# A change to a kernel

A Trainium2 kernel in raw Bass. Each change is traced through the code before it is run; then its result is given, and at the end why.

## The inputs

From the reference program:

~~~python
D_MODEL = 2048
BATCH = 1
SEQ = 256
DEPTH = 2
CHUNK = 64
Q_BLOCK = 128
FOX_HEAD_DIM = 128
FOX_HEADS = D_MODEL // (2 * FOX_HEAD_DIM)
FOX_WIDTH = FOX_HEADS * FOX_HEAD_DIM
CONV_CHANNELS = D_MODEL - FOX_WIDTH
CONV_WIDTH = 31
IN0_WIDTH = 3 * FOX_WIDTH + FOX_HEADS + 2 * CONV_CHANNELS
GDN_HEAD_DIM = 128
GDN_QK_HEADS = D_MODEL // GDN_HEAD_DIM
GDN_V_HEADS = 2 * GDN_QK_HEADS
GDN_QK_WIDTH = GDN_QK_HEADS * GDN_HEAD_DIM
GDN_V_WIDTH = GDN_V_HEADS * GDN_HEAD_DIM
GDN_QKV_WIDTH = 2 * GDN_QK_WIDTH + GDN_V_WIDTH
SHORT_CONV = 4
IN1_WIDTH = GDN_QKV_WIDTH + GDN_V_WIDTH + 2 * GDN_V_HEADS
D_FF = -(-8 * D_MODEL // (3 * 256)) * 256
N_EVEN = (DEPTH + 1) // 2
N_ODD = DEPTH // 2
NORM_EPS = 1e-6
kernel_name = "hybrid_fox_conformer_gdn_trunk"
~~~

The reference program's inputs, by name, type and shape:

~~~text
x: float32 [1, 256, 2048]
norm_mix0: float32 [1, 2048]
w_in0: float32 [1, 2048, 5128]
fgate_bias0: float32 [1, 8]
conv_w0: float32 [1, 31, 1024]
conv_b0: float32 [1, 1024]
conv_ln_g0: float32 [1, 1024]
conv_ln_b0: float32 [1, 1024]
w_out0: float32 [1, 2048, 2048]
norm_mix1: float32 [1, 2048]
w_in1: float32 [1, 2048, 12352]
short_conv1: float32 [1, 4, 8192]
a_log1: float32 [1, 32]
dt_bias1: float32 [1, 32]
o_norm1: float32 [1, 128]
w_out1: float32 [1, 4096, 2048]
norm_ffn: float32 [2, 2048]
w_gate: float32 [2, 2048, 5632]
w_up: float32 [2, 2048, 5632]
w_down: float32 [2, 5632, 2048]
final_norm: float32 [2048]
~~~

## The kernel

This version passes the check below. Parts that the changes do not touch are left out, as marked.

~~~python
import math
from contextlib import ExitStack
import concourse.bass as bass
from concourse import mybir
F32 = mybir.dt.float32
F32R = mybir.dt.float32r
BF16 = mybir.dt.bfloat16
ALU = mybir.AluOpType
ACT = mybir.ActivationFunctionType
AX = mybir.AxisListType
P = 128
T = 256
TT = T // P
D = 2048
KT = D // P
GW = 512
GM = GW // P
NCH = 4
# ... lines 19 to 21 left out
HEADS0 = 8
CONV_W = 31
CT = 8
F_COL = 3 * 1024
GLU_COL = F_COL + HEADS0
QK_HEADS = 16
V_HEADS = 32
# ... lines 29 to 33 left out
G_MIX0, G_MIX1, G_FFN0, G_FFN1, G_FINAL = 0, 16, 32, 48, 64
CB, LG, LB, ON, NVEC = 80, 88, 96, 104, 105
NORM_COL = (G_MIX0, G_FFN0, G_MIX1, G_FFN1, G_FINAL)
class Group:
    def __init__(self, w, col, rhs, kind, kc=4, row=0, step=0, at=0, norm=None, k0=0):
        self.w, self.col, self.rhs, self.kind = w, col, rhs, kind
        self.kc, self.row, self.step, self.at, self.norm, self.k0 = kc, row, step, at, norm, k0
class Segment:
    def __init__(self, name, n, groups, deltanet=False, unrolled=False):
        self.name, self.n, self.groups, self.unrolled = name, n, groups, unrolled
# ... lines 44 to 51 left out
        self.G = s.first + len(s.groups) * i + b
# ... lines 53 to 100 left out
    at = resid = pair = scaled = conv = silu = summed = 0
    for n, s in enumerate(segs):
        s.first, s.scaled, s.conv, s.silu = at, scaled, conv, silu
# ... lines 104 to 110 left out
        s.resid, s.pair = resid, pair
# ... lines 112 to 115 left out
def trunk(nc, x, norm_mix0, w_in0, fgate_bias0, conv_w0, conv_b0, conv_ln_g0, conv_ln_b0, w_out0,
# ... lines 117 to 129 left out
    with ctx:
# ... lines 131 to 135 left out
        def sb(name, shape, dt=F32, at=None):
            size = 2 if dt == BF16 else 4
            for s in shape[1:]:
                size *= s
            if at is None:
                at = region((size + 31) // 32 * 32)
            return nc.alloc_sbuf_tensor_at(name, shape, dt, offset=base + at)
# ... lines 143 to 148 left out
        h_at = region(2 * KT * 2 * T * 4)
        hs = [sb(f"hs{p}", [P, KT, 2, T], F32R, at=h_at + p * 32768) for p in range(2)]
        r_at = region(KT * T * 4)
        xT = sb("xT", [P, KT, T], at=r_at)
        xn_at = region(8192)
        xn = sb("xn", [P, 2, 4, T], at=xn_at)
# ... lines 155 to 158 left out
        sq_acc = sb("sq_acc", [P, T])
# ... lines 160 to 162 left out
        ident = sb("ident", [P, P])
        ones = sb("ones", [P, P])
        triu = sb("triu", [P, P])
        gate_cb = sb("gate_cb", [P, TT, V_HEADS])
        vec = sb("vec", [P, NVEC])
        cw_at = region(1024)
        conv_w = sb("conv_w", [P, CONV_W, CT], at=cw_at)
        short_w = sb("short_w", [P, 4, 64])
        bias = sb("bias", [P, 72])
# ... lines 172 to 175 left out
        h1 = h_at + 32768
# ... lines 177 to 183 left out
        rsum = sb("rsum", [P, 2, TT], at=h1 + 25760)
        rinv = sb("rinv", [P, 2, TT], at=h1 + 25792)
        sp = [sb(f"sp{n}", [P, 64], at=h1 + 28672 + 256 * n) for n in range(8)]
        u_pad = sb("u_pad", [P, CT, CONV_W - 1 + T], at=h_at + 16384)
        u_sq = sb("u_sq", [P, CT, T], at=x_at)
        prod = sb("prod", [P, 2, CT - CONV_DVE, T], at=ut_at)
        conv = sb("conv", [P, CT, T], at=xn_at)
# ... lines 191 to 197 stand in the diff
        wsm = sb("wsm", [P, KT, 64], at=h1 + 16384)
        wsm_s = sb("wsm_s", [P, KT, P], F32R, at=h1 + 20480)
        nar = sb("nar", [P, GW], at=h1 + 30720)
        qk_in = sb("qk_in", [P, 2, SQ, T], at=h_at)
        ys = sb("ys", [P, SQ, T], at=h_at + 4096)
        vs = sb("vs", [P, SV, T], at=h_at + 8192)
        vb = sb("vb", [P, SV, TT, P], at=h_at + 8192)
# ... lines 205 to 214 left out
        I = sb("I", [P, SV, 3, P], at=h_at + 53248)
# ... lines 216 to 229 left out
        ctx.enter_context(nc.sbuf_tensor("arena", [P, top[0] // 4], F32))
        acc = ctx.enter_context(nc.psum_tensor("acc", [P, GM, GW], F32))
        aux = [ctx.enter_context(nc.psum_tensor(f"aux{n}", [P, 512], F32)) for n in range(4)]
        def sem(name):
            return ctx.enter_context(nc.semaphore(name))
# ... lines 235 to 242 stand in the diff
        xn_ready, xsh_ready, xs_ready = sem("xn_ready"), sem("xsh_ready"), sem("xs_ready")
        gate_silu, h_prod, h_hi, h_ready = sem("gate_silu"), sem("h_prod"), sem("h_hi"), sem("h_ready")
        nar_mm, nar_cp = sem("nar_mm"), sem("nar_cp")
        wsm_in, wsm_hi, wsm_lo, wsm_mm = [sem(f"wsm_in{n}") for n in range(2)], sem("wsm_hi"), sem("wsm_lo"), sem("wsm_mm")
        sp_dve, sp_act = sem("sp_dve"), sem("sp_act")
        fox_pe0, fox_cp = sem("fox_pe0"), sem("fox_cp")
        glu_sig, glu_made, conv_step = sem("glu_sig"), sem("glu_made"), sem("conv_step")
        conv_start, conv_act, conv_added = sem("conv_start"), sem("conv_act"), sem("conv_added")
        ln_pe, ln_dve, ln_act = sem("ln_pe"), sem("ln_dve"), sem("ln_act")
        fx_scores, fx_turned, fx_out = sem("fx_scores"), sem("fx_turned"), sem("fx_out")
        fx_biased, fx_masked, fx_max, fx_exp = sem("fx_biased"), sem("fx_masked"), sem("fx_max"), sem("fx_exp")
        fx_recip, fx_normed, fx_copied = sem("fx_recip"), sem("fx_normed"), sem("fx_copied")
        fx_hi, fx_lo, ln_hi, ln_lo = sem("fx_hi"), sem("fx_lo"), sem("ln_hi"), sem("ln_lo")
        gg_pe, gg_dve, gg_act = sem("gg_pe"), sem("gg_dve"), sem("gg_act")
        sc_step, conv_silu = sem("sc_step"), sem("conv_silu")
        l2_act, l2_pe, l2_dve = sem("l2_act"), sem("l2_pe"), sem("l2_dve")
        gd_pe = [sem(f"gd_pe{a}") for a in range(SQ)]
        gd_dve = [sem(f"gd_dve{a}") for a in range(SQ)]
        gd_act = [sem(f"gd_act{a}") for a in range(SQ)]
        gd_pool, inv_dve, rms_o = sem("gd_pool"), sem("inv_dve"), sem("rms_o")
        rows_out, l_rows, i_rows = sem("rows_out"), sem("l_rows"), sem("i_rows")
        ld_out, ld_in, xd_out, xd_in = sem("ld_out"), sem("ld_in"), sem("xd_out"), sem("xd_in")
        pool_mark, act_mark = sem("pool_mark"), sem("act_mark")
        fg_tmp, fox_lf = sem("fg_tmp"), sem("fox_lf")
        og_saved, og_back, scaled = sem("og_saved"), sem("og_back"), sem("scaled")
# ... lines 268 to 274 stand in the diff
            return {"x": xs, "h0": hs[0], "h1": hs[1]}[g.rhs][:, g.k0:]
        def walk(eng, visit, peel_first=True):
            before = None
            for s in segs:
                last = len(s.groups) - 1
# ... lines 280 to 303 left out
        def apart(pool):
            pool.sem_inc(pool_mark, 1)
# ... lines 306 to 324 left out
        def y_bank(g, t):
            return aux[2 * g + t][:] if g < 2 else acc[:, 2 * g - 4 + t, :]
# ... lines 327 to 353 stand in the diff
                sp_e.dma_start(out[0, t * P:(t + 1) * P, :], stage[:, t]).then_inc(out_sent, 16)
            sp_e.wait_ge(out_sent, 16 * TT)
        def pool_program(pool):
            steps = [0]
            def link(ins):
                steps[0] += 1
                ins.then_inc(const_step, 1)
                pool.wait_ge(const_step, steps[0])
            def select(m, pattern, base_, mult, fill=0.0, op=ALU.is_ge):
                link(pool.affine_select(out=m, in_=m, compare_op=op, fill=fill, base=base_,
                                        pattern=pattern, channel_multiplier=mult))
            link(pool.memset(ident[:], 0.0))
            select(ident[:], [[-1, P]], 0, 1, fill=1.0, op=ALU.not_equal)
            link(pool.memset(ones[:], 1.0))
            link(pool.memset(triu[:], 1.0))
            select(triu[:], [[1, P]], 0, -1)
            for n, v in enumerate((EPS, P * EPS, TINY)):
# ... lines 371 to 376 stand in the diff
            def post(here):
                s, i, g, G = here.s, here.i, here.g, here.G
                if g.kind == "resid":
                    R = resid_no(here)
                    for m in range(GM):
# ... lines 382 to 384 left out
                        nc.gpsimd.tensor_tensor(row, row, ut[:, m], ALU.add).then_inc(resid_added, 1)
                    if g.norm is not None:
                        for m in range(GM):
                            n = 16 * g.norm + 4 * i + m
                            pool.wait_ge(resid_added, 4 * R + m + 1)
                            pool.wait_ge(sq_added, n)
                            apart(pool)
                            row = resid_row(here, m)
                            nc.gpsimd.tensor_tensor(sq_one[:], row, row, ALU.mult).then_inc(sq_made, 1)
                            pool.wait_ge(sq_made, n - 15)
                            nc.gpsimd.tensor_tensor(sq_acc[:], sq_acc[:], sq_one[:], ALU.add).then_inc(sq_added, 1)
                if g.kind == "glu_gate":
                    pool.wait_ge(glu_sig, i + 1)
                    nc.gpsimd.tensor_tensor(u_pad[:, 4 * i:4 * i + 4, CONV_W - 1:], gt[:], ut[:],
                                            ALU.mult).then_inc(glu_made, 1)
                if g.kind == "up":
# ... lines 401 to 403 left out
                    nc.gpsimd.tensor_tensor(ut[:], gt[:], ut[:], ALU.mult).then_inc(h_prod, 1)
# ... lines 405 to 414 left out
            def visit(here, before, kc):
# ... lines 416 to 420 left out
                if here.starts and g.kind == "resid" and g.norm is not None:
                    pool.wait_ge(ss_ready, g.norm)
                    pool.memset(sq_acc[:], 0.0).then_inc(sq_zeroed, 1)
                    pool.wait_ge(sq_zeroed, g.norm)
                if s.name == "down2" and s.resid < 16 and here.starts:
                    pool.wait_ge(acc_ready, 4 * s.first)
                    pool.dma_start(wsm[:], w_in1[0, :, BA_COL:BA_COL + 64]
                                   .rearrange("(k p) n -> p k n", p=P)).then_inc(wsm_in[1], 16)
# ... lines 429 to 454 left out
        def scalar_program(act):
            def split_hi(G, c, kc, h):
                if kc == 1 and h == 1:
                    return
                act.wait_ge(raw_in[c], 16 * G + 16)
                if not (isinstance(G, int) and G == 0 and c < 2):
                    if c == 1:
                        act.wait_ge(acc_ready, 4 * G)
                    else:
                        act.wait_ge(w_used, 3 * G + (c - 1 if c else 0))
                k = slice(0, min(2, kc)) if h == 0 else slice(2, kc)
                nc.scalar.activation(w_hi[:, c % 2, k], raw[:, c, k], ACT.Copy).then_inc(hi_ready, 2 if kc == 1 else 1)
            def sums(G, m):
# ... lines 468 to 470 left out
                nc.scalar.activation(tmp[:, m % 2], acc[:, m, T:2 * T], ACT.Copy).then_inc(tmp_ready, 1)
# ... lines 472 to 487 left out
            def gains(here):
                g, i = here.g, here.i
                if g.kind == "resid" and g.norm in (1, 2, 3):
                    n = 4 * g.norm + i
                    act.wait_ge(xn_ready, n + 1)
                    act_apart(act)
                    nc.scalar.activation(xs[:, bass.ds(4 * i, 4), 0, :], xn[:, 0], ACT.Copy).then_inc(xsh_ready, 1)
            def og_upper(c0, count, src):
                for c in range(c0, c0 + count):
                    k = 4 * (c % 4)
# ... lines 498 to 541 stand in the diff
                if s.name == "qkv" and i == 1 and b == 0:
                    steps[0] = fox_act(act)
                ahead = s.name == "out0b" and here.starts
# ... lines 545 to 560 left out
                for c in range(NCH):
                    def split(h):
                        if ahead and c == 0:
                            return
                        if c < NCH - 1:
# ... lines 566 to 575 stand in the diff
                        act.wait_ge(og_back, 32)
                        og_upper(2, 2, qk_old)
                    if s.name == "in1_last" and b == 5 and c in (1, 2):
                        act.wait_ge(og_old_in, 16)
                        act.wait_ge(og_ready, 4)
                        all_heads(act, gd_pe, NP * (SETS - 1) + (P_Z6 if c == 1 else P_O))
                        og_upper(3 + c, 1, og_old)
                    if c == 0 and before is not None:
# ... lines 584 to 601 stand in the diff
                    if s.name == "qkv" and c < NCH - 1:
                        conv_taps_act(act, *ADDS(12 * i + 4 * b + c))
                    if c < NCH - 1:
# ... lines 605 to 615 left out
            nc.scalar.activation(rms_c[:], acc[:, 3, 0:TT], ACT.Sqrt, bias=eps[:, 0:1], scale=1.0 / D).then_inc(y_rms, 1)
# ... lines 617 to 633 left out
        def silu_act(act, here):
# ... lines 635 to 652 left out
            src = gt if here.b in here.s.conv_of else ut
            nc.scalar.activation(dst, src[:], ACT.Silu).then_inc(conv_silu, 1)
        def norm_act(act, n):
            act.wait_ge(ss_ready, n + 1)
            nc.scalar.activation(rms[:], aux[0][:, 0:T], ACT.Sqrt, bias=eps[:, 0:1], scale=1.0 / D).then_inc(rms_ready, 1)
            nc.scalar.activation(rms_c[:], aux[0][:, T:T + TT], ACT.Sqrt, bias=eps[:, 0:1], scale=1.0 / D)\
                .then_inc(rms_ready, 1)
# ... lines 660 to 666 stand in the diff
                if (n, c) == (1, 1):
                    softplus_act(act, 0)
# ... lines 669 to 679 left out
        def small_act(act, which, n):
            act.wait_ge(wsm_in[which], 16)
            nc.scalar.activation(wsm_s[:, :, 0:n], wsm[:, :, 0:n], ACT.Copy).then_inc(wsm_hi, 1)
        def narrow_copy(act, which, n):
            act.wait_ge(nar_mm, which + 1)
            nc.scalar.activation(nar[0:2 * n], aux[2][0:2 * n, :], ACT.Copy).then_inc(nar_cp, 1)
# ... lines 686 to 690 left out
        def fox_gate_act(act):
            act.wait_ge(fox_pe0, 1)
            nc.scalar.activation(ncT[:], aux[1][0:HEADS0, 0:T], ACT.Copy, scale=-math.sqrt(P)).then_inc(fox_cp, 1)
            nc.scalar.activation(cq[:].rearrange("p t h -> p (t h)"), aux[2][:, 0:16], ACT.Copy).then_inc(fox_cp, 1)
        def fox_act(act):
# ... lines 696 to 703 left out
            def turned(n):
                for p in range(2):
                    act.wait_ge(fx_turned, 2 * n + p + 1)
                    nc.scalar.activation(pT[:, p], aux[2 * p + 1][:, 0:384], ACT.Copy).then_inc(fx_copied, 1)
            def high(n):
                for p in range(2):
                    act.wait_ge(fx_out, 2 * n + p + 1)
                    nc.scalar.activation(hs[0][:, 2 * n + p, 0, :], aux[2 * p + 1][:, 0:T], ACT.Copy).then_inc(fx_hi, 1)
            def ln_high(half):
                cs = slice(4 * half, 4 * half + 4)
                for c in range(4 * half, 4 * half + 4):
                    last = nc.scalar.activation(u_sq[:, c], conv[:, c], ACT.Silu, scale=vec[:, LG + c:LG + c + 1],
                                                bias=vec[:, LB + c:LB + c + 1])
                last.then_inc(ln_act, 1)
                act.wait_ge(ln_act, 4 + half)
                nc.scalar.activation(hs[0][:, 8 + 4 * half:12 + 4 * half, 0, :], u_sq[:, cs], ACT.Copy).then_inc(ln_hi, 1)
# ... lines 720 to 746 left out
            for t in range(TT):
                last = nc.scalar.activation(rms[:, t * P:(t + 1) * P], aux[2 * t][:, 384:512], ACT.Sqrt,
                                            bias=eps[:, 0:1], scale=1.0 / 1024)
# ... lines 750 to 858 left out
        def vector_program(dve):
# ... lines 860 to 871 left out
            def room(here, before):
# ... lines 873 to 889 left out
                elif kind.startswith("gdn"):
                    dve.wait_ge(resid_added, 4 * s.resid)
# ... lines 892 to 898 left out
            def gain_split(n, i):
                for k in range(4):
                    kt = 4 * i + k
# ... lines 902 to 904 left out
                last.then_inc(xn_ready, 1)
# ... lines 906 to 909 left out
            def post(here):
# ... lines 911 to 913 left out
                if g.kind == "resid":
                    if g.norm in (1, 2, 3):
                        dve.wait_ge(resid_added, 4 * resid_no(here) + 4)
                        dve.wait_ge(xs_ready, 4 * g.norm + here.i)
# ... lines 918 to 948 left out
            def long_conv(s, i, b, c):
                n = 4 * b + c
                if s.name == "glu" and i == 1:
                    conv_taps_dve(dve, *TAPS(n - 8))
                if s.name == "qkv":
                    n += 12 * i
                    conv_taps_dve(dve, *TAPS(n))
                    if n == 0:
# ... lines 957 to 978 stand in the diff
                if s.name == "qkv" and i == 1 and b == 0:
                    steps[0] = fox_dve(dve)
# ... lines 981 to 994 left out
                for c in range(NCH):
                    def split(h):
                        if ahead and c == 0:
                            return
                        if c < NCH - 1:
                            split_lo(G, c + 1, g.kc, h)
# ... lines 1001 to 1006 stand in the diff
                    if c < NCH - 1 or not on:
                        split(1)
                    if s.name == "in1_last" and b == 2 and c == 1:
# ... lines 1010 to 1029 stand in the diff
                    if c < NCH - 1:
                        long_conv(s, i, b, c)
                        tick(steps, WOVEN(s, i, c, 1))
                    if c < NCH - 1:
# ... lines 1034 to 1060 left out
            for m in range(GM):
                row = xT[:, 4 * i + m]
                dve.wait_ge(acc_free, 4 * here.G + m + 1)
                nc.vector.tensor_tensor(row, row, ut[:, m], ALU.add).then_inc(resid_added, 1)
            dve.wait_ge(resid_added, 4 * R + 4)
            last_rows = xT[:, 4 * i:4 * i + 4]
            nc.vector.tensor_tensor(gt[:], last_rows, last_rows, ALU.mult).then_inc(y_sq, 1)
# ... lines 1068 to 1078 left out
        def first_lower(dve, c):
            dve.wait_ge(xsh_ready, c + 1)
            nc.vector.tensor_tensor(xs[:, 4 * c:4 * c + 4, 1, :], xn[:, c % 2],
                                    xs[:, 4 * c:4 * c + 4, 0, :].bitcast(F32), ALU.subtract).then_inc(xs_ready, 1)
        def norm_dve(dve, n):
            dve.wait_ge(rms_ready, 2 * n + 2)
            nc.vector.reciprocal(rstd[:], rms[:]).then_inc(rstd_ready, 1)
            nc.vector.reciprocal(rstd_c[:], rms_c[:]).then_inc(rstd_ready, 1)
            dve.wait_ge(rstd_ready, 2 * n + 2)
# ... lines 1088 to 1094 stand in the diff
                    fox_gate_dve(dve)
            if here.s.name == "in1_first":
                if (n, c) == (0, 0):
# ... lines 1098 to 1112 left out
        def fox_gate_dve(dve):
# ... lines 1114 to 1128 left out
            nc.vector.tensor_tensor(s0, ps[:, :, 0], s0, ALU.add).then_inc(fg_tmp, 1)
            dve.wait_ge(fg_tmp, 1)
            nc.vector.tensor_tensor(s0, s0, rstd_c[:].unsqueeze(2).to_broadcast([P, TT, HEADS0]), ALU.mult).then_inc(fg_tmp, 1)
            dve.wait_ge(fg_tmp, 2)
            nc.vector.tensor_tensor(s0, s0, fb, ALU.add).then_inc(fg_tmp, 1)
# ... lines 1134 to 1136 left out
            nc.vector.tensor_scalar(logf[:], w2(ln), -1.0, None, ALU.mult).then_inc(fox_lf, 1)
# ... lines 1138 to 1150 left out
        def gates_dve1(dve):
            z, az, e, u, ln, d, m, r = (t[:] for t in sp)
            ps = aux[3][:, 0:256].rearrange("p (t two n) -> p t two n", t=TT, two=2)
            nc.vector.tensor_tensor(small[:], ps[:, :, 0], small[:], ALU.add).then_inc(fg_tmp, 1)
# ... lines 1155 to 1218 left out
        def fox_dve(dve):
# ... lines 1220 to 1246 left out
            def low(n):
# ... lines 1248 to 1304 left out
        def gdn_dve(dve, j):
# ... lines 1306 to 1345 left out
            for a in range(SQ):
# ... lines 1347 to 1349 left out
                for r in range(2):
                    low, high = slice(64 * r, 64 * r + 32), slice(64 * r + 32, 64 * r + 64)
# ... lines 1352 to 1355 left out
                for r in range(2):
                    low, high = slice(64 * r, 64 * r + 32), slice(64 * r + 32, 64 * r + 64)
# ... lines 1358 to 1383 left out
        def invert(dve, j):
# ... lines 1385 to 1407 left out
            def rows(m):
                return m.unsqueeze(2).to_broadcast([P, 8, 8, 8])
            def cols(m):
# ... lines 1411 to 1476 left out
        def rows_load(pool, j, src, dst, landed):
            n = SV * 3 * P
            pool.dma_start(dst[:].rearrange("p h n c -> p (h n c)"),
                           g_rows[src:src + 1, bass.ds(n * j, n)].to_broadcast([P, n])).then_inc(landed, 16)
        def gdn_pool(pool, j):
# ... lines 1482 to 1508 left out
            for half in range(2):
                pool.dma_start(Lb[64 * half:64 * half + 64, 0:1024], l_diag).then_inc(ld_in, 16)
# ... lines 1511 to 1540 left out
        def fox_pool(pool):
            for h in range(HEADS0):
                pool.wait_ge(fx_biased, h + 1)
                w = sc[:, h % 2].rearrange("p t (x c) -> p (t x) c", c=P)[:, 0:4:3, :]
                pool.affine_select(out=w, in_=w, compare_op=ALU.is_ge, fill=NEG, base=0,
# ... lines 1546 to 1573 stand in the diff
                for t in range(TT):
                    last = mm(aux[0][:, T + t:T + t + 1], sq_acc[:, t * P:(t + 1) * P], ones[:, 0:1], start=True, stop=True)
                last.then_inc(ss_ready, 1)
# ... lines 1577 to 1583 left out
            def narrow_turn(which, n):
                pe.wait_ge(nar_cp, which + 1)
                for t in range(TT):
                    o = aux[3][:, 2 * n * t:2 * n * (t + 1)]
                    mm(o, nar[0:2 * n, t * P:(t + 1) * P], ident[0:2 * n, 0:2 * n], start=True, stop=False,
                       skip_group_check=True)
                    last = mm(o[:, 0:n], nar[0:n, T + t * P:T + (t + 1) * P], ident[0:n, 0:n], start=False, stop=True,
# ... lines 1591 to 1597 stand in the diff
                for low, tokens in V_QUARTER if c < NCH - 1 else V_LAST:
                    if low:
                        pe.wait_ge(lo_ready, 8 * G + 2 * c + 2)
                    w = w_lo if low else w_hi
                    for t, k, h in ((t, k, h) for t in tokens for k in range(4) for h in range(1 if low else 2)):
# ... lines 1603 to 1612 left out
            def visit(here, before, kc_):
# ... lines 1614 to 1621 left out
                for c in range(NCH):
# ... lines 1623 to 1626 left out
                    if s.name in NORMED and here.starts:
                        pe.wait_ge(xs_ready, 4 * g.norm + c + 1)
# ... lines 1629 to 1643 left out
                    for low, rows in QUARTER if c < NCH - 1 else LAST_QUARTER:
                        if low:
                            pe.wait_ge(lo_ready, 8 * G + 2 * c + 2)
# ... lines 1647 to 1653 stand in the diff
                            end = kk == NCH * g.kc - 1
                            cols = slice(m * P, (m + 1) * P)
                            if low:
                                last = mm(acc[:, m, T:2 * T], w_lo[:, c % 2, k, cols], r[:, kk, 0], start=False,
                                          stop=end, skip_group_check=True)
                                if c == NCH - 1 and k == g.kc - 1:
                                    last.then_inc(acc_ready, 1)
                                elif c < NCH - 1 and (m, k) == (GM - 1, g.kc - 1):
                                    last.then_inc(w_used, 1)
                            else:
                                mm(acc[:, m, :], w_hi[:, c % 2, k, cols], r[:, kk], start=kk == 0, stop=end,
# ... lines 1665 to 1670 stand in the diff
                        which = int(s.name == "in1_first")
                        if here.starts:
                            narrow(which, (HEADS0, 64)[which], c)
                        if G == s.first + 1 and c == 0:
                            narrow_turn(which, (HEADS0, 64)[which])
# ... lines 1676 to 1691 left out
                if s.name == "in1_first" and n == 1:
# ... lines 1693 to 1695 left out
                    mm(aux[2][:, 0:V_HEADS], ones[:], gate_g[:, 0], start=True, stop=True).then_inc(gg_pe, 1)
# ... lines 1697 to 1716 left out
            pe.wait_ge(sq_added, 16 * 4 + 12)
# ... lines 1718 to 1923 left out
NORMED = ("glu", "gu0", "in1_first")
# ... lines 1925 to 1942 left out
N_CONST = 8
# ... lines 1944 to 1958 left out
def kernel(**inputs):
# ... lines 1960 to 1970 left out
    rows = nc.dram_tensor("g_rows", (2, V_HEADS * 3 * P), _mybir.dt.float32, kind="Internal").ap()
# ... lines 1972 to 1977 left out
~~~

## The check

Each version is built for the chip and then run in the instruction-level simulator with its race detector on. The run must end, and the outputs must be finite and agree with the reference within bounds. A version can fail by a data race, a semaphore race, a deadlock, NaN or inf, wrong values, a read of memory that it has not written, or a refusal by the build. The simulator fills memory that was never written with NaN and refuses most reads of bytes that still belong to an earlier tile.

## Change 1, to the kernel above

~~~diff
--- before.py
+++ after.py
@@ -191,7 +191,8 @@
         sc = sb("sc", [P, 2, 2, T])
         pT = sb("pT", [P, 2, 384], at=h1 + 28672)
         stage = sb("stage", [P, TT, D], at=h1)
-        sq_all = sb("sq_all", [P, KT * T], at=h1)
+        sq_sum = sb("sq_sum", [P, 4 * T], at=h_at + 8192)
+        sq_new = sb("sq_new", [P, 4 * T], at=h_at + 12288)
         xg = sb("xg", [P, KT, T], at=h1 + 16384)
         vrow = sb("vrow", [P, 5, P], at=h_at)
         brow = sb("brow", [1, 72], at=h_at + 4096)
@@ -235,8 +236,10 @@
         raw_in = [sem(f"raw_in{n}") for n in range(NCH)]
         hi_ready, lo_ready, w_used = sem("hi_ready"), sem("lo_ready"), sem("w_used")
         acc_ready, tmp_ready, acc_free = sem("acc_ready"), sem("tmp_ready"), sem("acc_free")
-        const_in, x_in, const_step, const_pe, const_cp = (sem(n) for n in
-            ("const_in", "x_in", "const_step", "const_pe", "const_cp"))
+        const_in, const_step, const_pe, const_cp = (sem(n) for n in
+            ("const_in", "const_step", "const_pe", "const_cp"))
+        x_in = [sem(f"x_in{c}") for c in range(NCH)]
+        gain_in, gain_pe, gain_cp = sem("gain_in"), sem("gain_pe"), sem("gain_cp")
         x_trans, x_copied = sem("x_trans"), sem("x_copied")
         resid_added, sq_made, sq_added = sem("resid_added"), sem("sq_made"), sem("sq_added")
         ss_ready, rms_ready, rstd_ready = sem("ss_ready"), sem("rms_ready"), sem("rstd_ready")
@@ -268,7 +271,7 @@
         og_old_in = sem("og_old_in")
         og_hi, og_ready, sq_zeroed = sem("og_hi"), sem("og_ready"), sem("sq_zeroed")
         y_pe, y_out, out_sent = sem("y_pe"), [sem(f"y_out{t}") for t in range(TT)], sem("out_sent")
-        x_half, sq_tiles, sq_tree = sem("x_half"), sem("sq_tiles"), sem("sq_tree")
+        sq_tiles, sq_tree = sem("sq_tiles"), sem("sq_tree")
         xg_made, xg_last, y_sq, y_ss, y_rms, y_rstd = (sem(n) for n in
             ("xg_made", "xg_last", "y_sq", "y_ss", "y_rms", "y_rstd"))
         def rhs_of(g):
@@ -327,27 +330,53 @@
         def GAIN_AT(s):
             return 0 if s.name in NORMED else 1
         def NORM_AT(s):
-            return 2
+            return 3 if s.first == 0 else 2
+        def norm_here(here, c):
+            if here.s.first == 0:
+                return here.G == 1 and c == 0
+            return here.starts and c == NORM_AT(here.s) and here.s.name in NORMED
+        def x_bank(k):
+            return aux[2 * (k // 4 % 2) + k % 4 // 2][:, k % 2 * T:(k % 2 + 1) * T]
         def tick(steps, n=1):
             for _ in range(n):
                 next(steps[0], None)
         def is_first(G):
             return isinstance(G, int) and G == 0
         def sync_program(sp_e):
-            for half, landed in enumerate((x_half, x_in)):
-                cols = slice(half * D // 2, (half + 1) * D // 2)
-                sp_e.dma_start(stage[:, :, cols], x[0, :, cols].rearrange("(t p) d -> p t d", p=P)).then_inc(landed, 16)
+            def load_x(c):
+                cols = slice(c * GW, (c + 1) * GW)
+                sp_e.dma_start(stage[:, :, cols], x[0, :, cols].rearrange("(t p) d -> p t d", p=P)).then_inc(x_in[c], 16)
+            def load_constants():
+                sp_e.dma_start(wsm[:, :, 0:HEADS0], w_in0[0, :, F_COL:F_COL + HEADS0]
+                               .rearrange("(k p) n -> p k n", p=P)).then_inc(wsm_in[0], 16)
+                rows = [(norm_mix1, G_MIX1, 16), (norm_ffn, G_FFN0, 32), (final_norm, G_FINAL, 16), (conv_b0, CB, 8),
+                        (conv_ln_g0, LG, 8), (conv_ln_b0, LB, 8), (o_norm1, ON, 1)]
+                for src, r, n in rows:
+                    flat = src if len(src.shape) == 1 else src.rearrange("a b -> (a b)")
+                    sp_e.dma_start(vrow[r:r + n, 0, :], flat.rearrange("(a b) -> a b", b=P)).then_inc(const_in, 16)
+                cw = conv_w0[0].rearrange("w (c p) -> (w c) p", p=P)
+                sp_e.dma_start(vrow[0:124, 1, :], cw[0:124]).then_inc(const_in, 16)
+                sp_e.dma_start(vrow[0:124, 2, :], cw[124:248]).then_inc(const_in, 16)
+                sw = short_conv1[0].rearrange("w (c p) -> (w c) p", p=P)
+                sp_e.dma_start(vrow[:, 3, :], sw[0:128]).then_inc(const_in, 16)
+                sp_e.dma_start(vrow[:, 4, :], sw[128:256]).then_inc(const_in, 16)
+                sp_e.dma_start(brow[:, 0:8], fgate_bias0).then_inc(const_in, 16)
+                sp_e.dma_start(brow[:, 8:40], a_log1).then_inc(const_in, 16)
+                sp_e.dma_start(brow[:, 40:72], dt_bias1).then_inc(const_in, 16)
             def load(here, before, kc):
                 g, G = here.g, here.G
                 w = weights[g.w]
                 for c in range(NCH):
-                    if not is_first(G):
+                    if is_first(G):
+                        load_x(c)
+                    else:
                         sp_e.wait_ge(lo_ready, 8 * G + 2 * c - 6)
                     r0 = g.row + c * g.kc * P
                     col = bass.ds(g.col + g.step * here.i, GW)
                     sp_e.dma_start(raw[:, c, 0:g.kc], w[r0:r0 + g.kc * P, col].rearrange("(k p) n -> p k n", p=P))\
                         .then_inc(raw_in[c], 16)
-            sp_e.wait_ge(x_half, 16)
+                if is_first(G):
+                    load_constants()
             walk(sp_e, load, peel_first=False)
             for t in range(TT):
                 sp_e.wait_ge(y_out[t], 4)
@@ -371,6 +400,23 @@
                 link(pool.memset(eps[:, n:n + 1], v))
             assert steps[0] == N_CONST, steps[0]
             link(pool.memset(u_pad[:, :, 0:CONV_W - 1], 0.0))
+            for c in range(NCH):
+                quarter = xT[:, 4 * c:4 * c + 4].rearrange("p k t -> p (k t)")
+                pool.wait_ge(x_copied, 2 * c + 2)
+                if c:
+                    pool.wait_ge(sq_tree, c - 1)
+                apart(pool)
+                nc.gpsimd.tensor_tensor((sq_new if c else sq_sum)[:], quarter, quarter, ALU.mult).then_inc(sq_tiles, 1)
+                if c:
+                    pool.wait_ge(sq_tiles, c + 1)
+                    apart(pool)
+                    nc.gpsimd.tensor_tensor(sq_sum[:], sq_sum[:], sq_new[:], ALU.add).then_inc(sq_tree, 1)
+            pool.wait_ge(sq_tree, 3)
+            apart(pool)
+            nc.gpsimd.tensor_tensor(sq_sum[:, 0:2 * T], sq_sum[:, 0:2 * T], sq_sum[:, 2 * T:4 * T], ALU.add).then_inc(sq_tree, 1)
+            pool.wait_ge(sq_tree, 4)
+            apart(pool)
+            nc.gpsimd.tensor_tensor(sq_acc[:], sq_sum[:, 0:T], sq_sum[:, T:2 * T], ALU.add).then_inc(sq_added, KT)
             def resid_row(here, m):
                 t0 = 4 * (here.g.at if here.s.name == "in1_last" else here.i)
                 return xT[:, bass.ds(t0 + m, 1), :].rearrange("p a t -> p (a t)")
@@ -498,44 +544,29 @@
                     dst = xs if c < 4 else hs[0]
                     a = 4 * (c % 2)
                     nc.scalar.activation(dst[:, k:k + 4, 0, :], src[:, a:a + 4], ACT.Copy).then_inc(og_hi, 1)
-            rows = [(norm_mix0, G_MIX0, 16), (norm_mix1, G_MIX1, 16), (norm_ffn, G_FFN0, 32),
-                    (final_norm, G_FINAL, 16), (conv_b0, CB, 8), (conv_ln_g0, LG, 8), (conv_ln_b0, LB, 8),
-                    (o_norm1, ON, 1)]
-            for src, r, n in rows:
-                flat = src if len(src.shape) == 1 else src.rearrange("a b -> (a b)")
-                act.dma_start(vrow[r:r + n, 0, :], flat.rearrange("(a b) -> a b", b=P)).then_inc(const_in, 16)
-            cw = conv_w0[0].rearrange("w (c p) -> (w c) p", p=P)
-            act.dma_start(vrow[0:124, 1, :], cw[0:124]).then_inc(const_in, 16)
-            act.dma_start(vrow[0:124, 2, :], cw[124:248]).then_inc(const_in, 16)
-            sw = short_conv1[0].rearrange("w (c p) -> (w c) p", p=P)
-            act.dma_start(vrow[:, 3, :], sw[0:128]).then_inc(const_in, 16)
-            act.dma_start(vrow[:, 4, :], sw[128:256]).then_inc(const_in, 16)
-            act.dma_start(brow[:, 0:8], fgate_bias0).then_inc(const_in, 16)
-            act.dma_start(brow[:, 8:40], a_log1).then_inc(const_in, 16)
-            act.dma_start(brow[:, 40:72], dt_bias1).then_inc(const_in, 16)
-            act.dma_start(wsm[:, :, 0:HEADS0], w_in0[0, :, F_COL:F_COL + HEADS0]
-                           .rearrange("(k p) n -> p k n", p=P)).then_inc(wsm_in[0], 16)
-            def x_copy(k):
-                act.wait_ge(x_trans, k // 2 + 1)
-                for h in range(2):
-                    nc.scalar.activation(xT[:, k + h], acc[:, (k // 2) % 4, h * T:(h + 1) * T], ACT.Copy)\
+            act.dma_start(vrow[G_MIX0:G_MIX0 + KT, 0, :], norm_mix0[0].rearrange("(a b) -> a b", b=P)).then_inc(gain_in, 16)
+            def x_copy(c):
+                for n in range(2):
+                    act.wait_ge(x_trans, 2 * c + n + 1)
+                    k = 4 * c + 2 * n
+                    nc.scalar.activation(xT[:, k:k + 2].rearrange("p k t -> p (k t)"), aux[2 * (c % 2) + n][:], ACT.Copy)\
                         .then_inc(x_copied, 1)
-            for k in range(0, 8, 2):
-                x_copy(k)
-            act.wait_ge(const_pe, 6)
-            nc.scalar.activation(vec[:], aux[0][:, 0:NVEC], ACT.Copy).then_inc(const_cp, 1)
-            nc.scalar.activation(conv_w[:].rearrange("p w c -> p (w c)"), aux[1][:, 0:248], ACT.Copy).then_inc(const_cp, 1)
-            nc.scalar.activation(short_w[:].rearrange("p w c -> p (w c)"), aux[2][:, 0:256], ACT.Copy).then_inc(const_cp, 1)
-            nc.scalar.activation(bias[:], aux[3][:, 0:72], ACT.Copy).then_inc(const_cp, 1)
-            for k in range(8, KT, 2):
-                x_copy(k)
-            act.wait_ge(const_step, N_CONST)
-            for c in range(4):
+            def x_high(c):
                 act.wait_ge(xn_ready, c + 1)
                 nc.scalar.activation(xs[:, 4 * c:4 * c + 4, 0, :], xn[:, c % 2], ACT.Copy).then_inc(xsh_ready, 1)
-                if c == 1:
-                    split_hi(0, 0, 4, 0)
-                    split_hi(0, 0, 4, 1)
+            def constants():
+                act.wait_ge(const_pe, 6)
+                nc.scalar.activation(vec[:, KT:NVEC], aux[1][:, 248 + KT:248 + NVEC], ACT.Copy).then_inc(const_cp, 1)
+                nc.scalar.activation(conv_w[:].rearrange("p w c -> p (w c)"), aux[1][:, 0:248], ACT.Copy).then_inc(const_cp, 1)
+                nc.scalar.activation(short_w[:].rearrange("p w c -> p (w c)"), aux[3][:, 0:256], ACT.Copy).then_inc(const_cp, 1)
+                nc.scalar.activation(bias[:], aux[3][:, 256:328], ACT.Copy).then_inc(const_cp, 1)
+            act.wait_ge(const_step, N_CONST)
+            x_copy(0)
+            x_high(0)
+            split_hi(0, 0, 4, 0)
+            split_hi(0, 0, 4, 1)
+            x_copy(1)
+            x_high(1)
             steps = [iter(())]
             def visit(here, before, kc):
                 s, i, b, g, G = here.s, here.i, here.b, here.g, here.G
@@ -566,10 +597,19 @@
                             split_hi(G, c + 1, g.kc, h)
                         elif kc:
                             split_hi(G + 1, 0, kc, h)
+                    if is_first(G - 1) and c == 0:
+                        act.wait_ge(const_cp, 4)
                     split(0)
                     tick(steps, 2 if s.deltanet and c < NCH - 1 else 0)
                     if c < NCH - 1 or not s.deltanet:
                         split(1)
+                    if is_first(G):
+                        if c in (1, 2):
+                            x_high(c + 1)
+                        if c < 2:
+                            x_copy(c + 2)
+                        if c == 3:
+                            constants()
                     if c == 3 and before is not None and before.g.kind.startswith("gdn"):
                         silu_act(act, before)
                     if s.name == "in1_last" and b == 2 and c == 1:
@@ -584,18 +624,13 @@
                         post(before)
                     if c == GAIN_AT(s) and before is not None:
                         gains(before)
-                    if s.name == "glu" and here.starts and c == 0:
-                        for half in range(2):
-                            nc.scalar.activation(sq_all[:, half * 2048:(half + 1) * 2048],
-                                                 xT[:, 8 * half:8 * half + 8].rearrange("p k t -> p (k t)"), ACT.Square)\
-                                .then_inc(sq_tiles, 1)
                     if s is segs[-1] and isinstance(i, int) and i == s.n - 1 and c:
                         act.wait_ge(resid_added, 4 * (s.resid + c))
                         for k in range(4 * c - 4, 4 * c):
                             last = nc.scalar.activation(xg[:, k], xT[:, k], ACT.Copy, scale=vec[:, G_FINAL + k:G_FINAL + k + 1])
                         last.then_inc(xg_made, 1)
-                    if here.starts and c == NORM_AT(s) and g.norm is not None and g.kind != "resid" and s.name in NORMED:
-                        norm_act(act, g.norm)
+                    if norm_here(here, c):
+                        norm_act(act, s.groups[0].norm)
                     narrow_act(act, here, c)
                     if WOVEN(s, i, c):
                         tick(steps)
@@ -660,7 +695,7 @@
         def narrow_act(act, here, c):
             n = here.G - here.s.first
             if here.s.name == "glu":
-                if (n, c) == (0, 2):
+                if (n, c) == (0, 3):
                     small_act(act, 0, HEADS0)
                 if (n, c) == (1, 0):
                     narrow_copy(act, 0, HEADS0)
@@ -957,22 +992,25 @@
                         conv_start_dve(dve)
                     if c < NCH - 1:
                         conv_adds_dve(dve, *ADDS(n))
-            dve.wait_ge(const_step, N_CONST)
-            dve.wait_ge(const_cp, 4)
-            for c in range(4):
-                dve.wait_ge(x_copied, 4 * c + 4)
+            def x_gain(c):
                 if c >= 2:
                     dve.wait_ge(xs_ready, c - 1)
-                for k in range(4):
-                    kt = 4 * c + k
-                    last = nc.vector.tensor_scalar(xn[:, c % 2, k], xT[:, kt], vec[:, G_MIX0 + kt:G_MIX0 + kt + 1], None,
+                for k in range(4 * c, 4 * c + 4):
+                    if k % 2 == 0:
+                        dve.wait_ge(x_copied, k // 2 + 1)
+                    last = nc.vector.tensor_scalar(xn[:, c % 2, k % 4], xT[:, k], vec[:, G_MIX0 + k:G_MIX0 + k + 1], None,
                                                    ALU.mult)
                 last.then_inc(xn_ready, 1)
-                if c >= 1:
-                    first_lower(dve, c - 1)
-            first_lower(dve, 3)
+            dve.wait_ge(const_step, N_CONST)
+            dve.wait_ge(gain_pe, 1)
+            nc.vector.tensor_copy(vec[:, 0:KT], acc[:, 0, 0:KT]).then_inc(gain_cp, 1)
+            dve.wait_ge(gain_cp, 1)
+            x_gain(0)
+            first_lower(dve, 0)
+            x_gain(1)
             split_lo(0, 0, 4, 0)
             split_lo(0, 0, 4, 1)
+            first_lower(dve, 1)
             steps = [iter(())]
             def visit(here, before, kc):
                 s, i, b, g, G = here.s, here.i, here.b, here.g, here.G
@@ -1001,6 +1039,12 @@
                         elif kc:
                             split_lo(G + 1, 0, kc, h)
                     on = s.deltanet
+                    if is_first(G) and c in (1, 2):
+                        first_lower(dve, c + 1)
+                        if c == 1:
+                            x_gain(3)
+                    if is_first(G - 1) and c == 0:
+                        dve.wait_ge(const_cp, 4)
                     tick(steps, 1 if on and c < NCH - 1 else 0)
                     split(0)
                     tick(steps, 1 if on and c < NCH - 1 else 0)
@@ -1010,20 +1054,14 @@
                         og_lower(2, 2, qk_old)
                     if s.name == "in1_last" and b == 5 and c in (1, 2):
                         og_lower(3 + c, 1, og_old)
+                    if is_first(G) and c == 0:
+                        x_gain(2)
+                    if norm_here(here, c):
+                        norm_dve(dve, s.groups[0].norm)
                     if c == 0 and before is not None:
                         post(before)
                     if c == GAIN_AT(s) and before is not None and before.g.kind == "resid" and before.g.norm in (1, 2, 3):
                         gain_lower(before.g.norm, before.i)
-                    if s.name == "glu" and here.starts and c == 0:
-                        dve.wait_ge(sq_tiles, 2)
-                        for n in (2048, 1024, 512):
-                            dve.wait_ge(sq_tree, (2048, 1024, 512).index(n))
-                            nc.vector.tensor_tensor(sq_all[:, 0:n], sq_all[:, 0:n], sq_all[:, n:2 * n], ALU.add)\
-                                .then_inc(sq_tree, 1)
-                        dve.wait_ge(sq_tree, 3)
-                        nc.vector.tensor_tensor(sq_acc[:], sq_all[:, 0:T], sq_all[:, T:2 * T], ALU.add).then_inc(sq_added, KT)
-                    if here.starts and c == NORM_AT(s) and s.name in NORMED:
-                        norm_dve(dve, g.norm)
                     narrow_dve(dve, here, c)
                     if WOVEN(s, i, c):
                         tick(steps)
@@ -1088,7 +1126,7 @@
         def narrow_dve(dve, here, c):
             n = here.G - here.s.first
             if here.s.name == "glu":
-                if (n, c) == (0, 2):
+                if (n, c) == (0, 3):
                     small_lower(dve, 0, HEADS0)
                 if (n, c) == (1, 1):
                     small_dve(dve, 0, HEADS0)
@@ -1546,28 +1584,29 @@
                                    pattern=[[0, TT], [-1, P]], channel_multiplier=1).then_inc(fx_masked, 1)
         def tensor_program(pe):
             mm, tr = nc.tensor.matmul, nc.tensor.transpose
-            def x_turn(k):
-                if k >= 8:
-                    pe.wait_ge(x_copied, k - 6)
-                for h in range(2):
+            def x_turn(c):
+                pe.wait_ge(x_in[c], 16)
+                if c >= 2:
+                    pe.wait_ge(x_copied, 2 * c - 2)
+                for k in range(4 * c, 4 * c + 4):
                     for t in range(TT):
-                        last = tr(acc[:, (k // 2) % 4, h * T + t * P:h * T + (t + 1) * P],
-                                  stage[:, t, (k + h) * P:(k + h + 1) * P], ident[:])
-                last.then_inc(x_trans, 1)
+                        last = tr(x_bank(k)[:, t * P:(t + 1) * P], stage[:, t, k * P:(k + 1) * P], ident[:])
+                    if k % 2:
+                        last.then_inc(x_trans, 1)
+            def constants():
+                pe.wait_ge(const_in, 16 * 14)
+                pe.wait_ge(x_copied, 2 * NCH)
+                tr(aux[1][:, 248:248 + NVEC], vrow[0:NVEC, 0, :], ident[0:NVEC, 0:NVEC]).then_inc(const_pe, 1)
+                tr(aux[1][:, 0:124], vrow[0:124, 1, :], ident[0:124, 0:124]).then_inc(const_pe, 1)
+                tr(aux[1][:, 124:248], vrow[0:124, 2, :], ident[0:124, 0:124]).then_inc(const_pe, 1)
+                tr(aux[3][:, 0:128], vrow[:, 3, :], ident[:]).then_inc(const_pe, 1)
+                tr(aux[3][:, 128:256], vrow[:, 4, :], ident[:]).then_inc(const_pe, 1)
+                mm(aux[3][:, 256:328], ones[0:1, :], brow[:], start=True, stop=True).then_inc(const_pe, 1)
             pe.wait_ge(const_step, N_CONST_PE)
-            pe.wait_ge(x_half, 16)
-            for k in range(0, 8, 2):
-                x_turn(k)
-            pe.wait_ge(const_in, 16 * 15)
-            tr(aux[0][:, 0:NVEC], vrow[0:NVEC, 0, :], ident[0:NVEC, 0:NVEC]).then_inc(const_pe, 1)
-            tr(aux[1][:, 0:124], vrow[0:124, 1, :], ident[0:124, 0:124]).then_inc(const_pe, 1)
-            tr(aux[1][:, 124:248], vrow[0:124, 2, :], ident[0:124, 0:124]).then_inc(const_pe, 1)
-            tr(aux[2][:, 0:128], vrow[:, 3, :], ident[:]).then_inc(const_pe, 1)
-            tr(aux[2][:, 128:256], vrow[:, 4, :], ident[:]).then_inc(const_pe, 1)
-            mm(aux[3][:, 0:72], ones[0:1, :], brow[:], start=True, stop=True).then_inc(const_pe, 1)
-            pe.wait_ge(x_in, 16)
-            for k in range(8, KT, 2):
-                x_turn(k)
+            pe.wait_ge(gain_in, 16)
+            tr(acc[:, 0, 0:KT], vrow[0:KT, 0, :], ident[0:KT, 0:KT]).then_inc(gain_pe, 1)
+            x_turn(0)
+            x_turn(1)
             def norm(n):
                 pe.wait_ge(sq_added, 16 * n + 16)
                 mm(aux[0][:, 0:T], ones[:], sq_acc[:], start=True, stop=True)
@@ -1591,7 +1630,6 @@
                               skip_group_check=True)
                 last.then_inc(wsm_mm, 1)
             pe.wait_ge(const_step, N_CONST)
-            pe.wait_ge(const_cp, 4)
             steps = [iter(())]
             def values(here, c):
                 G = here.G
@@ -1647,7 +1685,7 @@
                         for n, (m, k) in enumerate((m, k) for m in rows for k in range(g.kc)):
                             if c == 0 and not low and k == 0:
                                 if is_first(G):
-                                    pe.wait_ge(x_copied, KT)
+                                    pe.wait_ge(gain_cp, 1)
                                 else:
                                     pe.wait_ge(acc_free, 4 * G + m - 3)
                             kk = g.kc * c + k
@@ -1665,6 +1703,12 @@
                                    skip_group_check=True)
                             if s.deltanet and n % 8 in ((7,) if low else (3, 7)):
                                 tick(steps)
+                        if is_first(G) and c < 2 and not low:
+                            x_turn(c + 2)
+                    if is_first(G) and c == 2:
+                        constants()
+                    if is_first(G - 1) and c == 0:
+                        pe.wait_ge(const_cp, 4)
                     if s.name in NORMED and here.starts and c == NORM_AT(s):
                         norm(g.norm)
                     if s.name in ("glu", "in1_first"):
~~~

### Trace

1. Hunks in order.
- SBUF: `sq_all` (h1) goes; `sq_sum`, `sq_new` come at `h_at + 8192` and `h_at + 12288`.
- Semaphores: `x_in` becomes four; `gain_in`, `gain_pe`, `gain_cp` are added; `x_half` goes.
- `NORM_AT` becomes 3 for the first segment; `norm_here` and `x_bank` (aux0 to aux3) are added.
- Sync: x arrives in quarters between weight loads; constants come last.
- Pool: squares of `xT` are reduced into `sq_acc`, `sq_added` += 16.
- Scalar: setup is split into `x_copy`, `x_high`, `constants`, partly inside group 0; the squares go; `norm_act` sits under `norm_here`.
- `narrow_act` and `narrow_dve`: small split at (0, 3), not (0, 2).
- Vector: `x_gain` and `first_lower` are spread over group 0; the tree goes; `norm_dve` moves ahead of `post(before)`.
- Tensor: gain transpose into `acc[:, 0, 0:KT]`, `x_turn` by quarters, `constants` in c = 2, and waits on `gain_cp` and `const_cp`.

2. Space. `sq_sum` is 4*256*4 = 4096 B, at h_at+8192 to 12288; `sq_new` ends at 16384, where `u_pad` begins. `vrow` takes 5*128*4 = 2560 B at h_at, and `brow` starts at 4096. `stage` is 2*2048*4 = 16384 B, ending where `wsm` begins, and `wsm_s` starts 4096 B later. No overlap among these.

3. Constants. `load_constants` increments `const_in` for 7 rows, 2 conv, 2 short conv and 3 bias transfers: 14. The reader waits for `16 * 14`, the full total, so one shared semaphore is sound. `norm_mix0` has `gain_in` to itself, and `vrow[0:16, 0]` is ordered for the gain transpose by `gain_in`. In `constants`, row 0 is read as `vrow[0:NVEC]`. Its first 16 rows are covered by the earlier wait on the same engine. The copy takes columns `248 + KT` to `248 + NVEC` into `vec[:, KT:NVEC]`, 89 columns on each side. aux1 reaches column 353 and aux3 column 328, both under 512.

4. Gain. Is `acc` overwritten before `vec` takes it? The vector copy increments `gain_cp`, and the first matmul has `pe.wait_ge(gain_cp, 1)`. Every start at kk = 0 follows that wait on the tensor queue. Closed.

5. x quarters. Quarters 0 and 1 use aux0/1 and aux2/3; `x_trans` reaches 4 and `x_copied` 4. In group 0, c = 0, `x_turn(2)` waits `x_copied` 2, so aux0/1 are read out. At c = 1, `x_turn(3)` waits 4, so aux2/3 are read out. This count assumes one high entry in `QUARTER`, whose definition is left out. `x_gain(2)` rewrites `xn[:, 0]` after `xs_ready` 1, which follows the scalar read through `xsh_ready`. `x_gain(3)` uses `xs_ready` 2 for slot 1. Both slots close.

6. Can group 0 progress?
- c = 0: scalar issues the split for chunk 1 and `x_copy(2)`. Vector issues its low split and `x_gain(2)`. Tensor supplies `x_trans` 5 and 6 after the high pass.
- c = 1: scalar runs `x_high(2)` (needs `xn_ready` 3, given by `x_gain(2)`) and then `x_copy(3)`. Vector runs `first_lower(2)` and `x_gain(3)`. `x_turn(3)` precedes the low pass, so no cycle arises.
- c = 2: `split_hi(0, 3)` needs `w_used` 2, given by chunk 1. `x_high(3)` and `first_lower(3)` follow. Tensor `constants` waits `x_copied` 8, already due.
- c = 3: scalar waits `w_used` 3, then `const_pe` 6. Both are supplied after chunk 2. The small split follows. The body of `narrow` is left out.

7. Squares. Pool waits `x_copied` 2, 4, 6, 8. Products give `sq_tiles` 1 to 4; quarter adds give `sq_tree` 1, 2, 3. For c = 2, `sq_new` is rewritten after `sq_tree` 1, and for c = 3 after 2. The first fold brings `sq_tree` to 4, and the last add gives `sq_added` 16. Tensor `norm(0)` at c = 3 waits for exactly 16. aux0 has been free since the `x_copied` 8 wait. Operands are SBUF only, as the Trainium skill's GPSIMD page requires, and each core stays on its own partitions. Closed.

8. Group 1, c = 0: who waits for whom? `norm_here` is true for G = 1, c = 0 on both engines.
- Vector: the new order is `norm_dve(dve, s.groups[0].norm)`, then `post(before)`. `norm_dve(0)` begins with `dve.wait_ge(rms_ready, 2 * n + 2)`, i.e. 2.
- Scalar: the order is `if c == 0 and before is not None:` / `post(before)`, then `gains`, then `if norm_here(here, c): norm_act(...)`. The only increments of `rms_ready` shown are the two Sqrt instructions in `norm_act`, so `rms_ready` stays 0 until scalar passes `post(before)`.

9. Does scalar `post(before)` need vector? Its body and three lines of `sums` are left out. What is printed: `sums` copies `acc[:, m, T:2 * T]` into `tmp[:, m % 2]` and increments `tmp_ready`. There are four m and two slots, so m = 2 overwrites the slot of m = 0. The reader of `tmp` must combine it with the PSUM half `acc[:, m, 0:T]`. The Trainium skill's PSUM page rules GPSIMD and DMA out of PSUM, and of scalar and vector the likely reader is vector. A kernel that passes the race detector must therefore hold the copy for m = 2 until vector has read m = 0, as `acc_free` would report.

10. Hand run for G = 1, c = 0. Scalar issues m = 0 and 1 (`tmp_ready` 2) and waits at m = 2 for vector's first consumption. Vector is in `norm_dve`, waiting for `rms_ready` 2, ahead of the `post(before)` that would consume. `norm_act` is behind the scalar wait in program order. Tensor has finished group 0 and `norm(0)`; at group 1 it waits `acc_free` 1 and cannot help. The cycle is vector → `rms_ready` → scalar `post` → vector.

11. Did the old order have this cycle? There, both norm calls ran in group 0, c = 2, with no `before` yet; group 0 was evicted a group later. For `gu0` and `in1_first`, the norm is at c = 2 while `post(before)` is at c = 0 on both engines. The cycle appears only where both fall on c = 0 in opposite orders. Nothing closes the question of step 8 except consumption of `tmp` outside vector `post`, and no such place is printed.

12. Remaining places. `constants` finishes scalar's reads of aux1 and aux3. `pe.wait_ge(const_cp, 4)` stands before `narrow_turn` writes aux3. Scalar and vector also wait for 4 at G = 1. These close.

13. Ranking. The data accesses of group 0 traced above are ordered by printed lines. The opposite order of norm and post at group 1, c = 0 blocks on every schedule, provided the hidden `sums` lines hold the two-slot wait that step 9 calls for. The forecast is a hang before group 0 is evicted.

Verdict before the run: it deadlocks (chance of passing: 17 in 100).

### Result

The version passed the check. It also gave the right result on a Trainium2 chip.

## Why change 1 passed

A near version failed with a data race:

~~~text
PsumBankConflict: PSUM bank conflict (core 0): Activation READ(aux0) and the earlier DVE READ(aux0) both use PSUM bank 4, partitions 0-31, and nothing orders them: the earlier instruction is DVE instruction #3 and engine Activation is only synchronized with DVE instructions through #0.
Prior Instruction I-7663 : DVE TensorScalarPtr out=[dt.float32@xn_56_set+256:[[2048, 128], [1, 256]]] in=[dt.float32@aux0_set+256:[[512, 128], [1, 256]], dt.float32@vec_68_set+1:[[105, 128], [1, 1]]] op0=AluOpType.mult reverse0=False op1=AluOpType.bypass reverse1=False apply_transpose=False is_tensor_scalar_addr=False is_scalar_tensor_tensor=False is_tensor_tensor_scan=False negate_second_output=False 
[cut]
~~~

From that version to this one:

~~~diff
--- before.py
+++ after.py
@@ -998,6 +998,6 @@
                 for k in range(4 * c, 4 * c + 4):
                     if k % 2 == 0:
-                        dve.wait_ge(x_trans, k // 2 + 1)
-                    last = nc.vector.tensor_scalar(xn[:, c % 2, k % 4], x_bank(k), vec[:, G_MIX0 + k:G_MIX0 + k + 1], None,
+                        dve.wait_ge(x_copied, k // 2 + 1)
+                    last = nc.vector.tensor_scalar(xn[:, c % 2, k % 4], xT[:, k], vec[:, G_MIX0 + k:G_MIX0 + k + 1], None,
                                                    ALU.mult)
                 last.then_inc(xn_ready, 1)
@@ -1589,5 +1589,4 @@
                 if c >= 2:
                     pe.wait_ge(x_copied, 2 * c - 2)
-                    pe.wait_ge(xn_ready, c - 1)
                 for k in range(4 * c, 4 * c + 4):
                     for t in range(TT):
@@ -1598,5 +1597,4 @@
                 pe.wait_ge(const_in, 16 * 14)
                 pe.wait_ge(x_copied, 2 * NCH)
-                pe.wait_ge(xn_ready, NCH)
                 tr(aux[1][:, 248:248 + NVEC], vrow[0:NVEC, 0, :], ident[0:NVEC, 0:NVEC]).then_inc(const_pe, 1)
                 tr(aux[1][:, 0:124], vrow[0:124, 1, :], ident[0:124, 0:124]).then_inc(const_pe, 1)
~~~

The easiest place to break is the first use of the x transposes. Each one ends in aux0 to aux3, and two engines want it: scalar for `xT`, vector for the gained copy `xn`.

In the near version both were released by `x_trans`, and vector read `x_bank(k)`. The message names a DVE read of `aux0_set+256`, which is `x_bank(1)`, scaled by `vec` column 1. The Activation read is that of aux0, likely the `x_copy(0)` copy. Nothing orders the two in bank 4.

The deciding rule is stated by the message and the Trainium skill's PSUM page alike: two engines must not access one bank and quadrant at once, even when both only read.

Here `x_gain` waits `dve.wait_ge(x_copied, k // 2 + 1)` and reads `xT[:, k]`. The values k = 0, 2, 14 wait for 1, 2, 8, and `x_copied` rises once per pair. Vector therefore starts after that scalar copy and reads SBUF. Scalar is the only reader of these turned banks, so the `x_copied` waits on tensor alone guard their reuse, and the `xn_ready` waits on tensor can go.

The run also shows that `norm_dve` ahead of vector's `post(before)` does not block. Likely scalar's `sums` handshake is not what that post performs.

The trace in hindsight. Steps 9 and 10 went wrong; the call orders that step 8 lists are as printed. Step 9 took `def sums(G, m)` and its two `tmp` slots to be part of `post(before)`, and step 10 ran a cycle on that placement. The body of scalar's `post` is left out, and no printed line shows it calling `sums`. The two-slot argument may hold, but no printed line puts the handover inside either `post`. Scalar's call `post(before)` was thus never shown to wait for vector. Step 11 carried the placement on when it said that group 0 was evicted a group later, which no printed line shows. Step 13 then said the block comes "on every schedule" while hanging it on the same assumption. With that body out of view, the question should have been left open.

For the aux banks, step 5 checked only whether tensor rewrites them after scalar has read them. It never asked whether vector reads the same bank beside scalar, which is the risk the near version met. The printed `x_copied` wait and the `xT[:, k]` operand in `x_gain` close it. The counts in steps 2, 3 and 7 stand.

To carry over. When a change spreads the evacuation of PSUM tiles over scalar and vector, check for each bank that no second engine reads it unordered, read against read included. Call a crossed order of calls on two engines a deadlock only after the wait inside each call is in view.
